# A change to a kernel

A Trainium2 kernel in raw Bass. Each change is traced through the code before it is run; then its result is given, and at the end why.

## The inputs

From the reference program:

~~~python
D_MODEL = 1024
BATCH = 1
SEQ = 512
DEPTH = 2
DEC_BATCH = 1
DEC_SEQ = 512
PAST_LEN = 128
N_MIXERS = 2
N_POOL_LAYERS = (DEPTH + 1) // 2
N_ATTN_LAYERS = DEPTH // 2
POOL_WINDOWS = (2, 4, 8, 16)
N_POOL_GROUPS = len(POOL_WINDOWS)
POOL_GROUP_DIM = D_MODEL // N_POOL_GROUPS
HEAD_DIM = 128
N_HEADS = D_MODEL // HEAD_DIM
N_KV_HEADS = 2
GQA_GROUP = N_HEADS // N_KV_HEADS
QKV_DIM = (N_HEADS + 2 * N_KV_HEADS) * HEAD_DIM
ROPE_AXIS_DIM = HEAD_DIM // 2
ROPE_THETA = 10000.0
GRID_W = 64
Q_BLOCK = 128
D_FF = int(math.ceil(8 * D_MODEL / 3 / 256) * 256)
EPS = 1e-6
kernel_name = "hybrid_pool_gqa_axialrope_encoder"
_drawn_inputs = setup_inputs
def setup_inputs(seed: int = 0) -> dict:
    key = jax.random.key(seed)
    ks = jax.random.split(key, 16)
    f32 = jnp.float32
    nrm = lambda k, shape, s: jax.random.normal(k, shape, f32) * s
    return {
        "x_prompt": nrm(ks[0], (BATCH, SEQ, D_MODEL), 1.0),
        "x_sample": nrm(ks[1], (DEC_BATCH, DEC_SEQ, D_MODEL), 1.0),
        "norm_mix": 1.0 + nrm(ks[2], (DEPTH, D_MODEL), 0.05),
        "norm_ffn": 1.0 + nrm(ks[3], (DEPTH, D_MODEL), 0.05),
        "pool_w": nrm(ks[4], (N_POOL_LAYERS, N_POOL_GROUPS, POOL_GROUP_DIM, POOL_GROUP_DIM), POOL_GROUP_DIM ** -0.5),
        "pool_b": nrm(ks[5], (N_POOL_LAYERS, N_POOL_GROUPS, POOL_GROUP_DIM), 0.02),
        "pool_scale": 1.0 + nrm(ks[6], (N_POOL_LAYERS, D_MODEL), 0.1),
        "attn_w_qkv": nrm(ks[7], (N_ATTN_LAYERS, D_MODEL, QKV_DIM), D_MODEL ** -0.5),
        "attn_q_gain": 1.0 + nrm(ks[8], (N_ATTN_LAYERS, HEAD_DIM), 0.05),
        "attn_k_gain": 1.0 + nrm(ks[9], (N_ATTN_LAYERS, HEAD_DIM), 0.05),
        "attn_w_o": nrm(ks[10], (N_ATTN_LAYERS, N_HEADS * HEAD_DIM, D_MODEL), (N_HEADS * HEAD_DIM) ** -0.5),
        "ffn_w_gate_up": nrm(ks[11], (DEPTH, D_MODEL, 2 * D_FF), D_MODEL ** -0.5),
        "ffn_w_down": nrm(ks[12], (DEPTH, D_FF, D_MODEL), D_FF ** -0.5),
    }
def setup_inputs(seed=0):
    import zlib
    import numpy as np
    out = dict(_drawn_inputs(seed))
    spreads = {}
    factors = {'attn_q_gain': 8.0, 'attn_k_gain': 8.0}
    for name, (base, spread) in spreads.items():
        noise = np.random.default_rng([zlib.crc32(name.encode()), seed]).standard_normal(out[name].shape)
        drawn = base * np.exp(spread * noise) if base else spread * noise
        out[name] = __import__('jax').numpy.asarray(drawn.astype(out[name].dtype))
    for name, factor in factors.items():
        out[name] = (out[name] * factor).astype(out[name].dtype)
    return out
~~~

## The kernel

This version passes the check below. Parts that the changes do not touch are left out, as marked.

~~~python
from contextlib import ExitStack
import concourse.bass as bass
from concourse import mybir
F32 = mybir.dt.float32
F32R = mybir.dt.float32r
ALU = mybir.AluOpType
ACT = mybir.ActivationFunctionType
AX = mybir.AxisListType
P = 128
D = 1024
KC = D // P
T = 512
NB = 2
# ... lines 14 to 17 left out
HEADS, KVH, HD = 8, 2, 128
# ... lines 19 to 23 left out
UNIT = 1024
RAW = 3
RING = 6
U_POOL = 0
U_FFN0 = U_POOL + 2
N_FFN = NG * 3 * GF
N_QKV = 2 * KVH + HEADS
U_QKV = U_FFN0 + N_FFN
U_WO = U_QKV + NB * N_QKV
U_FFN1 = U_WO + NB * KC
U_END = U_FFN1 + N_FFN
U_FFN = (U_FFN0, U_FFN1)
N_TILE = NG * GF * NB
N_DOWN = NG * KC * NB
BODIES = 2
# ... lines 39 to 48 stand in the diff
def build(nc, x_prompt, x_sample, norm_mix, norm_ffn, pool_w, pool_b, pool_scale, w_qkv, q_gain,
          k_gain, w_o, w_gu, w_down, rope_cos, rope_sin, edge_tab, y_prompt, y_sample):
    with ExitStack() as ctx:
        base = (nc.sbuf_base + 31) // 32 * 32
        top = [base]
# ... lines 54 to 67 left out
        k_hi = at("k_hi", [P, KVH, NB * T], F32R, o_act)
        k_lo = at("k_lo", [P, KVH, NB * T], F32R, o_act + 8192)
        v_hi = at("v_hi", [P, NB * T // P, KVH * HD], F32R, o_act + 16384)
        v_lo = at("v_lo", [P, NB * T // P, KVH * HD], F32R, o_act + 24576)
# ... lines 72 to 74 left out
        w_hi_t = at("w_hi_t", [P, RING, UNIT], F32R, o_ring)
        w_lo_t = at("w_lo_t", [P, RING, UNIT], F32R, o_ring + RING * UNIT * 4)
# ... lines 77 to 81 left out
        h_hi = {k: [half_hi[b if k < 3 else 1 - b] for b in range(NB)] for k in range(4)}
        h_lo = {k: [half_lo[b if k < 3 else 1 - b] for b in range(NB)] for k in range(4)}
        qg, rot, qsq, cos_t, sin_t = tmp[0:2], tmp[2:4], tmp[4:6], tmp[6], tmp[7]
        vec_in = at("vec_in", [N_VEC, P], F32, o_tmp)
        q_store = [at(f"q_store{i}", [P, HEADS // 2, NB * T], F32, o_ring + i * RING * UNIT * 4 + 2 * UNIT * 4)
# ... lines 87 to 90 left out
        qs_hi = at("qs_hi", [P, 2, T], F32R, o_h + 24576)
        qs_lo = at("qs_lo", [P, 2, T], F32R, o_h + 28672)
        o_hi = [at("o_hi0", [P, HEADS, T], F32R, o_h + 32768), at("o_hi1", [P, HEADS, T], F32R, o_h)]
        o_lo = [at("o_lo0", [P, HEADS, T], F32R, o_h + 49152), at("o_lo1", [P, HEADS, T], F32R, o_h + 16384)]
# ... lines 95 to 103 left out
        bank = [ctx.enter_context(nc.psum_tensor(f"bank{i}", [P, T], F32)) for i in range(8)]
        b_gate, b_up, b_down = bank[0:2], bank[2:4], bank[4:8]
        b_score, b_out, b_turn, b_side = bank[0:2], bank[2], bank[3:6], bank[6:8]
# ... lines 107 to 114 left out
        w_hi, w_lo = sem("w_hi"), sem("w_lo")
# ... lines 116 to 123 left out
        proj_done, p_sq, p_gain, p_ms, p_sqrt = sem("proj_done"), sem("p_sq"), sem("p_gain"), sem("p_ms"), sem("p_sqrt")
        rot_in = [sem("rot_in0"), sem("rot_in1")]
        p_r, p_cos, p_sin, p_sum, p_fin, p_hi, p_done = (sem("p_r"), sem("p_cos"), sem("p_sin"), sem("p_sum"),
                                                        sem("p_fin"), sem("p_hi"), sem("p_done"))
        v_half = sem("v_half")
        v_filled, v_hi_done, v_lo_done, tables_in = sem("v_filled"), sem("v_hi_done"), sem("v_lo_done"), sem("tables_in")
        a_qhi, a_q, s_filled, a_max, a_exp = sem("a_qhi"), sem("a_q"), sem("s_filled"), sem("a_max"), sem("a_exp")
        a_rinv, a_prob, pt_filled, a_pthi, a_ptlo = sem("a_rinv"), sem("a_prob"), sem("pt_filled"), sem("a_pthi"), sem("a_ptlo")
        o_filled, o_copied = sem("o_filled"), sem("o_copied")
        o0_pool_hi, o0_pool = sem("o0_pool_hi"), sem("o0_pool")
        o0_hi, o0_split, o1_hi, o1_split = sem("o0_hi"), sem("o0_split"), sem("o1_hi"), sem("o1_split")
        wo_filled, wo_added = sem("wo_filled"), sem("wo_added")
        y_turned, y_act, y_dve, y_out = sem("y_turned"), sem("y_act"), sem("y_dve"), sem("y_out")
        block = ctx.enter_context(nc.Block())
        def tok(b):
            return slice(b * T, (b + 1) * T)
        def slot(u):
            if U_QKV <= u < U_FFN1:
                return (u - U_QKV) % 2
            if u >= U_FFN1:
                return (u - U_FFN1) % RING
            return (u - U_FFN0) % RING
# ... lines 146 to 155 left out
        def _(sp):
            def load_unit(u, src, shape, w_lo_before=None):
                if w_lo_before is not None:
                    sp.wait_ge(w_lo, w_lo_before)
                elif u >= RAW:
                    sp.wait_ge(w_lo, u - RAW + 1)
# ... lines 162 to 226 left out
            def rotate(p):
                sp.wait_ge(p_gain, p + 1)
# ... lines 229 to 259 left out
        def wait_unit_used(eng, i):
            b, j = i // N_QKV, i % N_QKV
            if i >= NB * N_QKV:
                eng.wait_ge(wo_filled, i - NB * N_QKV + 1)
            elif j == 2:
                eng.wait_ge(v_half, b + 1)
            elif j == 3:
                eng.wait_ge(v_filled, 2 * (b + 1))
            else:
                eng.wait_ge(proj_done, N_PROJ * b + (j if j < 2 else j - 2) + 1)
# ... lines 270 to 275 left out
        def _(pe):
            def product(out, parts, first, last, done=None):
                n = len(parts)
                for i, (w, m) in enumerate(parts):
                    ins = pe.matmul(out, w, m, start=first and i == 0, stop=last and i == n - 1)
                if done is not None:
                    ins.then_inc(done, 1)
            def three(whi, wlo, mhi, mlo):
                return [(whi, mhi), (whi, mlo), (wlo, mhi)]
# ... lines 285 to 293 left out
            for q in range(2 * NB * T // P):
                i, half = q // 2, q % 2
# ... lines 296 to 302 left out
                for c in range(4):
                    ins = pe.transpose(b_down[q % 4][:, c * P:(c + 1) * P],
                                       xin[:, i, (4 * half + c) * P:(4 * half + c + 1) * P], ident[:, :])
                ins.then_inc(x_turned, 1)
# ... lines 307 to 309 left out
            for b in range(NB):
                for g in range(4):
                    pe.wait_ge(w_lo, g // 2 + 1)
                    pe.wait_ge(m_lo, KC * b + 2 * g + 2)
                    for m in range(2):
# ... lines 315 to 320 left out
                        parts = []
# ... lines 322 to 326 left out
                        product(b_down[q % 4][:, :], parts, True, True, m_filled)
            def gate_up_half(layer, g, c, b, up, t, norm=None, n=None):
                u = gu_unit(layer, g, c, up)
                parts = []
                out = (b_up if up else b_gate)[t % 2]
                for k in range(KC):
                    whi, wlo = w_chunk(u, k)
                    hk = 2 * layer + 1
                    parts = three(whi, wlo, h_hi[hk][b][:, k, :], h_lo[hk][b][:, k, :])
                    if norm is not None:
                        pe.wait_ge(n_lo, (norm - 1) * 16 + KC * b + k + 1)
                    product(out[:, :], parts, k == 0, k == KC - 1,
                            None if k < KC - 1 else (up_done if up else gate_done))
            def tile(layer, g, t, j=None, norm=None, between=None):
                c, b = t % 2, t // 2
                n = N_TILE * layer + 4 * g + t
                step = 0 if j is None else j * (4 * BODIES)
                ustep = 0 if j is None else j * (6 * BODIES)
                if 4 * g + t >= 2:
                    pe.wait_ge(prod_done, step + n - 1)
                for up in range(2):
                    if b == 0:
                        pe.wait_ge(w_lo, ustep + gu_unit(layer, g, c, up) + 1)
                    gate_up_half(layer, g, c, b, up, t, norm if up == 0 and c == 0 else None)
                    if between is not None and up == 0:
                        between()
            def down_bank(layer, g, b, m, j=None):
                i = KC * b + m
                q = N_DOWN * layer + 16 * g + i
                step = 0 if j is None else j * (16 * BODIES)
                if 16 * g + i >= 4:
                    pe.wait_ge(down_added, step + q - 3)
                parts = []
                for c in range(GF):
                    whi, wlo = w_chunk(down_unit(layer, g, c), m)
                    parts += three(whi, wlo, act_hi[:, g % 2, c, tok(b)], act_lo[:, g % 2, c, tok(b)])
                product(b_down[i % 4][:, :], parts, True, True, down_filled)
            def down(layer, g, j=None):
                tstep = 0 if j is None else j * (4 * BODIES)
                ustep = 0 if j is None else j * (6 * BODIES)
                pe.wait_ge(w_lo, ustep + down_unit(layer, g, 1) + 1)
# ... lines 368 to 383 left out
            def down_last(layer, inside):
                g = NG - 1
                pe.wait_ge(w_lo, down_unit(layer, g, 1) + 1)
                pe.wait_ge(act_lo_done, N_TILE * (layer + 1))
                for b in range(NB):
                    for m in range(KC):
                        down_bank(layer, g, b, m)
                        if b == 1 and m == 2 and inside is not None:
                            inside()
# ... lines 393 to 457 stand in the diff
                    r = 4 * a + sc
                    if r >= 3:
                        pe.wait_ge(a_ptlo, r - 2)
                    for i in range(4):
                        ins = pe.transpose(b_turn[r % 3][:, i * P:(i + 1) * P], prob[:, i, sc * P:(sc + 1) * P],
                                           ident[:, :])
                    ins.then_inc(pt_filled, 1)
            def attend(a):
                b, kv = a // 8, a % 8 // 4
                if a >= 1:
                    pe.wait_ge(o_copied, a)
                for sc in range(4):
                    pe.wait_ge(a_ptlo, 4 * a + sc + 1)
# ... lines 471 to 521 stand in the diff
                    mean_square(3, 0, bank[1])
            swiglu(1, 3, lambda: mean_square(3, 1, b_down[0]))
            down_last(1, None)
            for q in range(2 * NB * T // P):
                i, half = q // 2, q % 2
                if q % 8 == 0:
                    pe.wait_ge(down_added, N_DOWN * 2 - 8 + q)
                if q >= 4:
                    if half == 0:
# ... lines 531 to 533 left out
                for c in range(4):
                    ins = pe.transpose(bank[q % 4][:, c * P:(c + 1) * P],
                                       x[:, 4 * half + c, i * P:(i + 1) * P], ident[:, :])
                ins.then_inc(y_turned, 1)
        @block.scalar
        def _(act):
            def split_hi(u, step=None):
                if step is None:
                    act.wait_ge(raw_in[u % RAW], 16 * (u // RAW + 1))
                else:
                    act.wait_ge(raw_in[u % RAW], step * (16 * 6 * BODIES // RAW) + 16 * (u // RAW + 1))
                nc.scalar.copy(w_hi_t[:, slot(u), :], raw[:, u % RAW, :]).then_inc(w_hi, 1)
            def square(k, r, ready):
# ... lines 547 to 555 left out
                nc.scalar.activation(dst[:, :], x[:, c, tok(b)], ACT.Square).then_inc(n_sq, 1)
# ... lines 557 to 560 left out
            def norm_hi(k, b, c):
                i = 16 * (k - 1) + KC * b + c
                act.wait_ge(n_full, i + 1)
                nc.scalar.copy(h_hi[k][b][:, c, :], full[i % 2][:, :]).then_inc(n_hi, 1)
            for i in range(NB * T // P):
                act.wait_ge(x_turned, 2 * i + 1)
                nc.scalar.copy(x[:, 0:4, i * P:(i + 1) * P],
                               b_down[(2 * i) % 4][:, :].rearrange("p (c t) -> p c t", c=4)).then_inc(x_copied_act, 1)
# ... lines 569 to 595 left out
            for i in range(16):
                b, c = i // KC, i % KC
                act.wait_ge(m_full, i + 1)
                nc.scalar.copy(h_hi[0][b][:, c, :], full[i % 2][:, :]).then_inc(m_hi, 1)
# ... lines 600 to 615 left out
            root(1, 1, b_down[0])
            for c in range(KC):
                norm_hi(1, 1, c)
            def silu(layer, g, t, j=None):
                i = 4 * g + t
                n = N_TILE * layer + i
                step = 0 if j is None else j * (4 * BODIES)
                act.wait_ge(gate_done, step + n + 1)
                if i >= 2:
                    act.wait_ge(prod_done, step + n - 1)
                nc.scalar.activation(silu_t[t % 2][:, :], b_gate[t % 2][:, :], ACT.Silu).then_inc(silu_done, 1)
            def hidden_hi(layer, g, t, j=None):
                c, b = t % 2, t // 2
                step = 0 if j is None else j * (4 * BODIES)
                act.wait_ge(prod_done, step + N_TILE * layer + 4 * g + t + 1)
                nc.scalar.copy(act_hi[:, g % 2, c, tok(b)], full[t % 2][:, :]).then_inc(act_hi_done, 1)
            def group(layer, g, j=None):
                tstep = 0 if j is None else j * (4 * BODIES)
                dstep = 0 if j is None else j * (16 * BODIES)
                for t in range(4):
                    silu(layer, g, t, j)
                    hidden_hi(layer, g, t, j)
                    if t >= 2:
                        act.wait_ge(up_done, tstep + N_TILE * layer + 4 * g + t + 1)
                        for up in range(2):
                            u = gu_unit(layer, g, t - 2, up) + RING
                            if u < U_FFN[layer] + N_FFN or (layer == 0 and slot(u) < 2):
# ... lines 643 to 663 left out
            def gain(p, src):
# ... lines 665 to 669 left out
                g = V_KG if p % N_PROJ < KVH else V_QG
                nc.scalar.activation(qsq[p % 2][:, :], src[:, :], ACT.Square).then_inc(p_sq, 1)
                nc.scalar.activation(qg[p % 2][:, :], src[:, :], ACT.Copy,
                                     scale=vec[:, g:g + 1]).then_inc(p_gain, 1)
            def head_root(p, src):
                act.wait_ge(p_ms, p + 1)
                key = p % N_PROJ < KVH
                nc.scalar.activation(qsq[p % 2][:, :], src[:, :], ACT.Sqrt,
                                     bias=epst[:, 0:1] if key else epst[:, 1:2],
                                     scale=1.0 / HD if key else 1.0).then_inc(p_sqrt, 1)
                if key:
                    b, j = p // N_PROJ, p % N_PROJ
                    act.wait_ge(p_fin, KVH * b + j + 1)
                    nc.scalar.copy(k_hi[:, j, tok(b)], rot[p % 2][:, :]).then_inc(p_hi, 1)
            def split_next(i):
                if U_QKV + i + 2 < U_FFN1:
                    wait_unit_used(act, i)
                    split_hi(U_QKV + i + 2)
            def values_hi(b, banks):
                for t in range(2):
                    act.wait_ge(v_filled, 2 * b + t + 1)
                    nc.scalar.copy(v_hi[:, 4 * b + 2 * t:4 * b + 2 * t + 2, :],
                                   banks[t][:, :].rearrange("p (t f) -> p t f", t=2)).then_inc(v_hi_done, 1)
            gain(0, b_gate[0])
            split_next(0)
            root(2, 1, b_down[3])
            for c in range(4):
                norm_hi(2, 1, c)
            gain(1, b_gate[1])
# ... lines 699 to 706 stand in the diff
            for p in range(2, N_PROJ):
                gain(p, b_gate[p % 2])
# ... lines 709 to 717 stand in the diff
                        act.wait_ge(pt_filled, 4 * a)
                    else:
                        act.wait_ge(proj_done, N_PROJ)
                    nc.scalar.activation(prob[:, i, :], b_score[s % 2][:, :], ACT.Exp, bias=nmax[:, s % 8:s % 8 + 1],
                                         accum_out=rsum[:, s % 8:s % 8 + 1]).then_inc(a_exp, 1)
            def x_attn(c, b):
                act.wait_ge(wo_added, KC * b + c + 1)
                if c == 0 and b == 0:
                    act.wait_ge(p_cos, NB * N_PROJ)
                    act.wait_ge(p_done, NB * N_PROJ)
            def beside(kind, n):
                if kind == "p":
                    if n not in (N_PROJ, N_PROJ + KVH):
                        head_root(n - 1, b_side[1])
# ... lines 732 to 744 stand in the diff
                    act.wait_ge(pt_filled, r + 1)
# ... lines 746 to 761 stand in the diff
            act.wait_ge(o_copied, 16)
            for h in range(HEADS):
                nc.scalar.copy(o_hi[1][:, h, :], q_of(h, 1)).then_inc(o1_hi, 1)
            for r in range(7):
                square(3, r, x_attn)
            split_next(unit_of("w", 7))
            square(3, 7, x_attn)
            split_next(unit_of("w", 8))
            root(3, 0, bank[1])
            for c in range(KC):
                norm_hi(3, 0, c)
                square(3, 8 + c, x_attn)
                split_next(unit_of("w", 9 + c))
            for i in range(RING):
                split_hi(U_FFN1 + i)
            root(3, 1, b_down[0])
# ... lines 778 to 780 left out
            for i in range(NB * T // P):
                act.wait_ge(y_turned, 2 * i + 1)
                nc.scalar.copy(yout[:, i, 0:512], bank[(2 * i) % 4][:, :]).then_inc(y_act, 1)
        @block.vector
        def _(dve):
            def split_lo(u, step=None):
                dve.wait_ge(w_hi, u + 1 if step is None else step * (6 * BODIES) + u + 1)
                nc.vector.tensor_tensor(w_lo_t[:, slot(u), :], raw[:, u % RAW, :],
                                        w_hi_t[:, slot(u), :].bitcast(F32), ALU.subtract).then_inc(w_lo, 1)
# ... lines 790 to 792 left out
            def norm_full(k, b, c):
# ... lines 794 to 798 left out
                nc.vector.scalar_tensor_tensor(full[i % 2][:, :], x[:, c, tok(b)], vec[:, g:g + 1], stat[b][:, :],
                                               ALU.mult, ALU.mult).then_inc(n_full, 1)
            def norm_lo(k, b, c):
                i = 16 * (k - 1) + KC * b + c
                dve.wait_ge(n_hi, i + 1)
# ... lines 804 to 813 stand in the diff
                norm_lo(k, b, KC - 1)
            dve.wait_ge(vec_turned, 1)
            nc.vector.tensor_copy(vec[:, 0:N_VEC], bank[0][:, 0:N_VEC]).then_inc(vec_ready, 1)
            dve.wait_ge(vec_ready, 1)
            nc.vector.tensor_tensor(vec[:, V_BS:V_BS + KC], vec[:, V_PB:V_PB + KC], vec[:, V_PS:V_PS + KC],
                                    ALU.mult).then_inc(vec_ready, 1)
            for i in range(NB * T // P):
                dve.wait_ge(x_turned, 2 * i + 2)
                nc.vector.tensor_copy(x[:, 4:8, i * P:(i + 1) * P],
                                      b_down[(2 * i + 1) % 4][:, :].rearrange("p (c t) -> p c t", c=4)
                                      ).then_inc(x_copied_dve, 1)
            steps = [0]
            def chain(ins):
                steps[0] += 1
                ins.then_inc(m_step, 1)
                dve.wait_ge(m_step, steps[0])
            def row(b, c):
# ... lines 831 to 833 left out
                nc.vector.scalar_tensor_tensor(hp[i % 4][:, PAD:PAD + T], x[:, c, tok(b)],
# ... lines 835 to 845 left out
            def pooled_lo(b, c):
                i = KC * b + c
                dve.wait_ge(m_hi, i + 1)
                nc.vector.tensor_tensor(h_lo[0][b][:, c, :], full[i % 2][:, :], h_hi[0][b][:, c, :].bitcast(F32),
# ... lines 850 to 852 left out
            for b in range(NB):
# ... lines 854 to 858 left out
                for pair in range(4):
# ... lines 860 to 867 left out
                    elif b >= 1:
# ... lines 869 to 881 left out
            def hidden(layer, g, t, j=None):
# ... lines 883 to 885 left out
                step = 0 if j is None else j * (4 * BODIES)
                dve.wait_ge(silu_done, step + n + 1)
                dve.wait_ge(up_done, step + n + 1)
                if i >= 2:
                    dve.wait_ge(act_lo_done, step + n - 1)
# ... lines 891 to 894 left out
                dve.wait_ge(act_hi_done, step + n + 1)
# ... lines 896 to 898 left out
            def add_down(layer, g, i, j=None):
                q = N_DOWN * layer + 16 * g + i
                step = 0 if j is None else j * (16 * BODIES)
                dve.wait_ge(down_filled, step + q + 1)
                xc = x[:, i % KC, tok(i // KC)]
                nc.vector.tensor_tensor(xc, b_down[i % 4][:, :], xc, ALU.add).then_inc(down_added, 1)
            def group(layer, g, j=None):
                for t in range(4):
                    hidden(layer, g, t, j)
                    if t >= 2:
                        for up in range(2):
                            u = gu_unit(layer, g, t - 2, up) + RING
                            if u < U_FFN[layer] + N_FFN or (layer == 0 and slot(u) < 2):
# ... lines 912 to 928 left out
            norm_batch(2, 0, before=lambda c: add_down(0, NG - 1, KC + c))
            def rope(p):
                s, b, j = p % 2, p // N_PROJ, p % N_PROJ
                dve.wait_ge(p_sqrt, p + 1)
                nc.vector.reciprocal(qsq[s][:, :], qsq[s][:, :]).then_inc(p_r, 1)
                dve.wait_ge(rot_in[s], 64 * (p // 2 + 1))
                dve.wait_ge(tables_in, 32)
                nc.vector.tensor_tensor(rot[s][:, :], rot[s][:, :], sin_t[:, :], ALU.mult).then_inc(p_sin, 1)
                dve.wait_ge(p_cos, p + 1)
                dve.wait_ge(p_sin, p + 1)
                nc.vector.tensor_tensor(qg[s][:, :], qg[s][:, :], rot[s][:, :], ALU.add).then_inc(p_sum, 1)
                dve.wait_ge(p_sum, p + 1)
                dve.wait_ge(p_r, p + 1)
                if j < KVH:
                    nc.vector.tensor_tensor(rot[s][:, :], qg[s][:, :], qsq[s][:, :], ALU.mult).then_inc(p_fin, 1)
                    dve.wait_ge(p_hi, KVH * b + j + 1)
                    nc.vector.tensor_tensor(k_lo[:, j, tok(b)], rot[s][:, :], k_hi[:, j, tok(b)].bitcast(F32),
                                            ALU.subtract).then_inc(p_done, 1)
                else:
                    nc.vector.tensor_tensor(q_of(j - KVH, b), qg[s][:, :], qsq[s][:, :], ALU.mult).then_inc(p_done, 1)
            def split_next(i):
                if U_QKV + i + 2 < U_FFN1:
                    split_lo(U_QKV + i + 2)
            def values_lo(b, banks):
                for t in range(2):
                    dve.wait_ge(v_hi_done, 2 * b + t + 1)
                    tt = slice(4 * b + 2 * t, 4 * b + 2 * t + 2)
                    nc.vector.tensor_tensor(v_lo[:, tt, :], banks[t][:, :].rearrange("p (t f) -> p t f", t=2),
                                            v_hi[:, tt, :].bitcast(F32), ALU.subtract).then_inc(v_lo_done, 1)
            split_next(0)
# ... lines 959 to 961 left out
                if c >= 1:
                    norm_lo(2, 1, c - 1)
            split_next(1)
            for c in range(5, KC):
# ... lines 966 to 973 stand in the diff
            for p in range(2, N_PROJ):
# ... lines 975 to 981 stand in the diff
                    dve.wait_ge(a_prob, s - 7)
                nc.vector.tensor_reduce(nmax[:, s % 8:s % 8 + 1], b_score[s % 2][:, :], AX.X, ALU.max,
                                        negate=True).then_inc(a_max, 1)
            def normalise(s):
                dve.wait_ge(a_exp, s + 1)
                col = slice(s % 8, s % 8 + 1)
                nc.vector.reciprocal(rinv[:, col], rsum[:, col]).then_inc(a_rinv, 1)
# ... lines 989 to 1000 stand in the diff
                nc.vector.tensor_tensor(xc, b_side[w % 2][:, :], xc, ALU.add).then_inc(wo_added, 1)
            def beside(kind, n):
                if kind == "p":
                    if n not in (N_PROJ, N_PROJ + KVH):
                        rope(n - 1)
                    split_next(unit_of("p", n))
                elif kind == "v":
                    rope(11)
# ... lines 1009 to 1018 stand in the diff
                    dve.wait_ge(a_pthi, r + 1)
# ... lines 1020 to 1030 stand in the diff
                        nc.vector.tensor_tensor(o_lo[0][:, h, :], q_of(h, 0), o_hi[0][:, h, :].bitcast(F32),
                                                ALU.subtract).then_inc(o0_split, 1)
            for h in range(HEADS):
                dve.wait_ge(o1_hi, h + 1)
                nc.vector.tensor_tensor(o_lo[1][:, h, :], q_of(h, 1), o_hi[1][:, h, :].bitcast(F32),
                                        ALU.subtract).then_inc(o1_split, 1)
            add_wo(7)
            split_next(unit_of("w", 7))
            add_wo(8)
            split_next(unit_of("w", 8))
            inverse(3, 0)
            norm_full(3, 0, 0)
            for c in range(1, KC):
# ... lines 1044 to 1046 left out
                split_next(unit_of("w", 8 + c))
# ... lines 1048 to 1058 left out
        def _(pool):
# ... lines 1060 to 1081 left out
            def chain(ins):
                steps[0] += 1
                ins.then_inc(m_pstep, 1)
                pool.wait_ge(m_pstep, steps[0])
            def add_mixed(q):
                b, c = q // KC, q % KC
                pool.wait_ge(m_scaled, q + 1)
                nc.gpsimd.tensor_tensor(out=x[:, c, tok(b)], in0=x[:, c, tok(b)], in1=silu_t[q % 2][:, :],
                                        op=ALU.add).then_inc(m_x, 1)
            for b in range(NB):
                for pair in range(4):
# ... lines 1093 to 1097 left out
                    window_sums(nc.gpsimd, hp[(KC * b + 2 * pair + 1) % 4], bufs, pair + 1, chain,
                                final=lambda ins: ins.then_inc(m_psum, 1))
# ... lines 1100 to 1107 left out
                add_squares(1, r)
            for r in range(16):
                add_squares(2, r)
            def times_cos(p):
                pool.wait_ge(rot_in[p % 2], 64 * (p // 2 + 1))
# ... lines 1113 to 1119 stand in the diff
                if a == 0:
                    pool.wait_ge(proj_done, N_PROJ)
                    pool.wait_ge(v_filled, 2)
                if a >= 2:
                    pool.wait_ge(s_filled, 4 * (a - 1))
                src = q_of(a % 8, a // 8)
                nc.gpsimd.tensor_scalar(qs_hi[:, a % 2, :], src, 1.0, 0.0, ALU.mult, ALU.add).then_inc(a_qhi, 1)
# ... lines 1127 to 1136 stand in the diff
                if a == 8:
                    pool.wait_ge(proj_done, NB * N_PROJ)
                    pool.wait_ge(o_copied, 8)
                    for h in range(4):
                        nc.gpsimd.tensor_scalar(o_hi[0][:, h, :], q_of(h, 0), 1.0, 0.0, ALU.mult,
                                                ALU.add).then_inc(o0_pool_hi, 1)
                        pool.wait_ge(o0_pool_hi, h + 1)
                        nc.gpsimd.tensor_tensor(out=o_lo[0][:, h, :], in0=q_of(h, 0),
                                                in1=o_hi[0][:, h, :].bitcast(F32), op=ALU.subtract
                                                ).then_inc(o0_pool, 1)
            for r in range(16):
                add_squares(3, r)
def window_sums(eng, src, bufs, levels, chain, final=None):
    lo, hi, cur = 1, TP, src
    for level in range(levels):
# ... lines 1152 to 1158 left out
        ins = eng.tensor_tensor(out=dst[:, lo:hi], in0=a, in1=b, op=ALU.add)
        if level == levels - 1 and final is not None:
            final(ins)
        else:
            chain(ins)
        cur = dst
    return cur
def tables():
# ... lines 1167 to 1177 left out
    for g, w in enumerate(WINDOWS):
# ... lines 1179 to 1185 left out
def kernel(**inputs):
# ... lines 1187 to 1192 left out
    for name, a in [(n, np.ascontiguousarray(inputs[n])) for n in _INS] + [
            ("rope_cos", cos), ("rope_sin", sin), ("edge_tab", edge)]:
        arrays[f"in_{name}"] = a
        args.append(nc.dram_tensor(f"in_{name}", a.shape, mybir.dt.from_np(a.dtype), kind="ExternalInput").ap())
    for name in ("y_prompt", "y_sample"):
        args.append(nc.dram_tensor(f"out_{name}", (1, T, D), F32, kind="ExternalOutput").ap())
# ... lines 1199 to 1201 left out
~~~

## The check

Each version is built for the chip and then run in the instruction-level simulator with its race detector on. The run must end, and the outputs must be finite and agree with the reference within bounds. A version can fail by a data race, a semaphore race, a deadlock, NaN or inf, wrong values, a read of memory that it has not written, or a refusal by the build. The simulator fills memory that was never written with NaN and refuses most reads of bytes that still belong to an earlier tile.

## Change 1, to the kernel above

~~~diff
--- before.py
+++ after.py
@@ -39,10 +39,9 @@
 LOOPS = (NG - 2) // BODIES
 FIRST_PEELED = 1 + LOOPS * BODIES
 N_PROJ = KVH + HEADS
-BESIDE = {0: [("p", 10), ("p", 11)], 1: [("v", 1)], 2: [("p", 12)], 3: [("p", 13), ("p", 14)], 4: [("p", 15)],
-          5: [("p", 16), ("p", 17)], 6: [("p", 18)], 7: [("p", 19)], 8: []}
-for _a in range(9, 16):
-    BESIDE[_a] = [("w", _a - 9)]
+BESIDE = {-1: [("p", 10)], 0: [("p", 11)], 1: [("v", 1)], 2: [("p", 12)], 3: [("p", 13)], 4: [("p", 14)],
+          5: [("p", 15)], 6: [("p", 16), ("p", 17)], 7: [("p", 18), ("p", 19)], 8: [("s", 19)]}
+BESIDE |= {a: [("w", a - 9)] for a in range(9, 16)}
 V_MIX, V_FFN, V_PB, V_PS, V_QG, V_KG = 0, 16, 32, 40, 48, 49
 N_VEC = 50
 V_BS = 50
@@ -393,65 +392,69 @@
             mean_square(1, 0, bank[3])
             swiglu(0, 1, lambda: mean_square(1, 1, b_down[0]))
             down_last(0, lambda: mean_square(2, 0, bank[1]))
-            def project(p, out, bank_free):
+            def project(p, out, bank_free, quarter=None):
                 b, u = p // N_PROJ, U_QKV + unit_of("p", p)
-                if p > 0 and bank_free is not None:
-                    pe.wait_ge(p_gain, bank_free)
-                pe.wait_ge(w_lo, u + 1)
-                for k in range(KC):
+                if quarter in (None, 0):
+                    if bank_free > 0:
+                        pe.wait_ge(p_gain, bank_free)
+                    pe.wait_ge(w_lo, u + 1)
+                for k in range(KC) if quarter is None else range(2 * quarter, 2 * quarter + 2):
                     whi, wlo = w_chunk(u, k)
                     if p == 0:
                         pe.wait_ge(n_lo, 16 + k + 1)
                     product(out[:, :], three(whi, wlo, h_hi[2][b][:, k, :], h_lo[2][b][:, k, :]),
                             k == 0, k == KC - 1, proj_done if k == KC - 1 else None)
+                    if k == 1 and p > 0 and p not in (KVH, N_PROJ + KVH):
+                        if p <= N_PROJ:
+                            head_square(p - 1, b_up[(p - 1) % 2], p - 2)
+                        else:
+                            head_square(p - 1, b_side[1], p - 1)
             def head_square(p, out, bank_free):
                 pe.wait_ge(p_sq, p + 1)
                 if bank_free > 0:
                     pe.wait_ge(p_sqrt, bank_free)
                 pe.matmul(out[:, :], ones[:, :], qsq[p % 2][:, :], start=True, stop=True).then_inc(p_ms, 1)
-            def values(b, banks, after_first=None):
-                for half in range(2):
-                    u = U_QKV + N_QKV * b + 2 + half
+            def values(b, banks, quarter):
+                half = quarter // 2
+                u = U_QKV + N_QKV * b + 2 + half
+                if quarter % 2 == 0:
                     pe.wait_ge(w_lo, u + 1)
-                    for t in range(4):
-                        parts = []
-                        for k in range(4 * half, 4 * half + 4):
-                            c0 = (k % 4) * 256
-                            hh = h_hi[2][b][:, k, t * P:(t + 1) * P]
-                            hl = h_lo[2][b][:, k, t * P:(t + 1) * P]
-                            wh, wl = w_hi_t[:, slot(u), c0:c0 + 256], w_lo_t[:, slot(u), c0:c0 + 256]
-                            parts += [(hh, wh), (hh, wl), (hl, wh)]
-                        out = banks[t // 2][:, (t % 2) * 256:(t % 2) * 256 + 256]
-                        for i, (w, m) in enumerate(parts):
-                            ins = pe.matmul(out, w, m, start=half == 0 and t % 2 == 0 and i == 0,
-                                            stop=half == 1 and i == len(parts) - 1, skip_group_check=True)
-                        if half == 0 and t == 3:
-                            ins.then_inc(v_half, 1)
-                        if half == 1 and t % 2 == 1:
-                            ins.then_inc(v_filled, 1)
-                    if half == 0 and after_first is not None:
-                        after_first()
-            project(0, b_gate[0], None)
+                for t in range(2 * (quarter % 2), 2 * (quarter % 2) + 2):
+                    parts = []
+                    for k in range(4 * half, 4 * half + 4):
+                        c0 = (k % 4) * 256
+                        hh = h_hi[2][b][:, k, t * P:(t + 1) * P]
+                        hl = h_lo[2][b][:, k, t * P:(t + 1) * P]
+                        wh, wl = w_hi_t[:, slot(u), c0:c0 + 256], w_lo_t[:, slot(u), c0:c0 + 256]
+                        parts += [(hh, wh), (hh, wl), (hl, wh)]
+                    out = banks[t // 2][:, (t % 2) * 256:(t % 2) * 256 + 256]
+                    for i, (w, m) in enumerate(parts):
+                        ins = pe.matmul(out, w, m, start=half == 0 and t % 2 == 0 and i == 0,
+                                        stop=half == 1 and i == len(parts) - 1, skip_group_check=True)
+                    if half == 0 and t == 3:
+                        ins.then_inc(v_half, 1)
+                    if half == 1 and t % 2 == 1:
+                        ins.then_inc(v_filled, 1)
+            project(0, b_gate[0], 0)
             mean_square(2, 1, b_down[3])
-            project(1, b_gate[1], None)
-            head_square(0, b_up[0], 0)
-            values(0, b_down[0:2], lambda: head_square(1, b_up[1], 0))
+            project(1, b_gate[1], 0)
+            for quarter in range(4):
+                values(0, b_down[0:2], quarter)
+                if quarter == 1:
+                    head_square(1, b_up[1], 0)
             for p in range(2, N_PROJ):
                 project(p, b_gate[p % 2], p - 1)
-                if p >= 3:
-                    head_square(p - 1, b_up[(p - 1) % 2], p - 2)
-            head_square(N_PROJ - 1, b_up[1], N_PROJ - 2)
-            def scores(a):
+            def score(a, i):
                 b, kv = a // 8, a % 8 // 4
-                pe.wait_ge(a_q, a + 1)
-                for i in range(4):
-                    s = 4 * a + i
-                    if s >= 2:
-                        pe.wait_ge(a_exp, s - 1)
-                    c = slice(i * P, (i + 1) * P)
-                    product(b_score[s % 2][:, :],
-                            three(qs_hi[:, a % 2, c], qs_lo[:, a % 2, c], k_hi[:, kv, tok(b)], k_lo[:, kv, tok(b)]),
-                            True, True, s_filled)
+                if i == 0:
+                    pe.wait_ge(a_q, a + 1)
+                s = 4 * a + i
+                if s >= 2:
+                    pe.wait_ge(a_exp, s - 1)
+                c = slice(i * P, (i + 1) * P)
+                product(b_score[s % 2][:, :],
+                        three(qs_hi[:, a % 2, c], qs_lo[:, a % 2, c], k_hi[:, kv, tok(b)], k_lo[:, kv, tok(b)]),
+                        True, True, s_filled)
             def turn_probs(a):
                 pe.wait_ge(a_prob, 4 * a + 4)
                 for sc in range(4):
@@ -471,51 +474,57 @@
                     t, c = 4 * b + sc, slice(kv * HD, (kv + 1) * HD)
                     product(b_out[:, :], three(v_hi[:, t, c], v_lo[:, t, c], pt_hi[:, sc, :], pt_lo[:, sc, :]),
                             sc == 0, sc == 3, o_filled if sc == 3 else None)
-            def project_out(w):
+            def project_out(w, quarter=None):
                 b, u = w // KC, U_WO + w
-                pe.wait_ge(w_lo, u + 1)
-                if w >= 2:
-                    pe.wait_ge(wo_added, w - 1)
-                else:
-                    pe.wait_ge(p_sqrt, NB * N_PROJ)
-                if w == 0:
-                    pe.wait_ge(o0_pool, 4)
-                    pe.wait_ge(o0_split, 4)
-                for k in range(HEADS):
+                if quarter in (None, 0):
+                    pe.wait_ge(w_lo, u + 1)
+                    if w >= 2:
+                        pe.wait_ge(wo_added, w - 1)
+                    else:
+                        pe.wait_ge(p_sqrt, NB * N_PROJ)
+                    if w == 0:
+                        pe.wait_ge(o0_pool, 4)
+                        pe.wait_ge(o0_split, 4)
+                for k in range(HEADS) if quarter is None else range(2 * quarter, 2 * quarter + 2):
                     if w == KC:
                         pe.wait_ge(o1_split, k + 1)
                     whi, wlo = w_chunk(u, k)
                     product(b_side[w % 2][:, :], three(whi, wlo, o_hi[b][:, k, :], o_lo[b][:, k, :]),
                             k == 0, k == HEADS - 1, wo_filled if k == HEADS - 1 else None)
-            def beside(kind, n):
-                if kind == "p":
-                    if n not in (N_PROJ, N_PROJ + KVH):
-                        head_square(n - 1, b_side[1], n - 1)
-                    if n == 12:
-                        pe.wait_ge(v_lo_done, 4)
-                    project(n, b_side[0], n)
-                elif kind == "v":
-                    head_square(11, b_side[1], 11)
-                    pe.wait_ge(p_sqrt, 12)
-                    pe.wait_ge(p_gain, 12)
-                    values(1, b_side)
-                else:
-                    project_out(n)
+            def beside(a, i):
+                pieces = BESIDE[a]
+                for step in range(i * len(pieces), (i + 1) * len(pieces)):
+                    (kind, n), quarter = pieces[step // 4], step % 4
+                    if kind == "p":
+                        if n == 12 and quarter == 0:
+                            pe.wait_ge(v_lo_done, 4)
+                        project(n, b_side[0], n if n > N_PROJ else 0, quarter)
+                    elif kind == "v":
+                        if quarter == 0:
+                            head_square(11, b_side[1], 11)
+                            pe.wait_ge(p_sqrt, 12)
+                            pe.wait_ge(p_gain, 12)
+                        values(1, b_side, quarter)
+                    elif kind == "w":
+                        project_out(n, quarter)
+                    elif quarter == 0:
+                        head_square(n, b_side[1], n)
+            pe.wait_ge(v_lo_done, 2)
+            beside(-1, 0)
+            beside(-1, 1)
             pe.wait_ge(p_sqrt, N_PROJ)
             pe.wait_ge(p_gain, N_PROJ)
-            pe.wait_ge(v_lo_done, 2)
-            scores(0)
+            for i in range(4):
+                score(0, i)
+                if i >= 2:
+                    beside(-1, i)
             for a in range(16):
                 turn_probs(a)
-                if a + 1 < 16:
-                    scores(a + 1)
-                for piece in BESIDE[a][:1]:
-                    beside(*piece)
+                for i in range(4):
+                    beside(a, i)
+                    if a + 1 < 16:
+                        score(a + 1, i)
                 attend(a)
-                for piece in BESIDE[a][1:]:
-                    beside(*piece)
-                if a == 7:
-                    head_square(2 * N_PROJ - 1, b_side[1], 2 * N_PROJ - 1)
             for w in range(7, 16):
                 project_out(w)
                 if w == 9:
@@ -699,8 +708,8 @@
             split_next(1)
             for c in range(4, KC):
                 norm_hi(2, 1, c)
+            split_next(2)
             head_root(0, b_up[0])
-            split_next(2)
             head_root(1, b_up[1])
             values_hi(0, b_down)
             split_next(3)
@@ -709,9 +718,8 @@
                 split_next(unit_of("p", p))
                 if p >= 3:
                     head_root(p - 1, b_up[(p - 1) % 2])
-            head_root(N_PROJ - 1, b_up[1])
-            def exps(a):
-                for i in range(4):
+            def exps(a, tiles=range(4)):
+                for i in tiles:
                     s = 4 * a + i
                     act.wait_ge(a_max, s + 1)
                     if a >= 1:
@@ -732,13 +740,16 @@
                     gain(n, b_side[0])
                     split_next(unit_of("p", n))
                 elif kind == "v":
-                    head_root(11, b_side[1])
                     split_next(N_QKV + 2)
                     values_hi(1, b_side)
                     split_next(N_QKV + 3)
+                elif kind == "s":
+                    head_root(n, b_side[1])
                 else:
                     split_next(unit_of("w", n))
+            head_root(N_PROJ - 1, b_up[1])
             exps(0)
+            beside("p", N_PROJ)
             for a in range(16):
                 for sc in range(4):
                     r = 4 * a + sc
@@ -746,16 +757,17 @@
                     if a >= 1:
                         act.wait_ge(o_filled, a)
                     nc.scalar.copy(pt_hi[:, sc, :], b_turn[r % 3][:, :]).then_inc(a_pthi, 1)
+                if BESIDE[a][0][0] == "v":
+                    head_root(11, b_side[1])
                 if a + 1 < 16:
-                    exps(a + 1)
-                for piece in BESIDE[a][:1]:
+                    exps(a + 1, range(2))
+                for piece in BESIDE[a][:-1]:
                     beside(*piece)
+                if a + 1 < 16:
+                    exps(a + 1, range(2, 4))
+                beside(*BESIDE[a][-1])
                 act.wait_ge(o_filled, a + 1)
                 nc.scalar.copy(q_of(a % 8, a // 8), b_out[:, :]).then_inc(o_copied, 1)
-                for piece in BESIDE[a][1:]:
-                    beside(*piece)
-                if a == 7:
-                    head_root(2 * N_PROJ - 1, b_side[1])
                 if a == 8:
                     for h in range(4, HEADS):
                         nc.scalar.copy(o_hi[0][:, h, :], q_of(h, 0)).then_inc(o0_hi, 1)
@@ -804,10 +816,12 @@
                 nc.vector.tensor_tensor(h_lo[k][b][:, c, :], full[i % 2][:, :], h_hi[k][b][:, c, :].bitcast(F32),
                                         ALU.subtract).then_inc(n_lo, 1)
             def norm_batch(k, b, before=None):
+                for c in range(4 if before is not None else 0):
+                    before(c)
                 inverse(k, b)
                 for c in range(KC):
-                    if before is not None:
-                        before(c)
+                    if before is not None and c + 4 < KC:
+                        before(c + 4)
                     norm_full(k, b, c)
                     if c >= 1:
                         norm_lo(k, b, c - 1)
@@ -966,8 +980,8 @@
                 norm_full(2, 1, c)
                 norm_lo(2, 1, c - 1)
             norm_lo(2, 1, KC - 1)
+            split_next(2)
             rope(0)
-            split_next(2)
             rope(1)
             values_lo(0, b_down)
             split_next(3)
@@ -975,7 +989,6 @@
                 split_next(unit_of("p", p))
                 if p >= 3:
                     rope(p - 1)
-            rope(N_PROJ - 1)
             def row_max(s):
                 dve.wait_ge(s_filled, s + 1)
                 if s >= 8:
@@ -989,12 +1002,13 @@
                 dve.wait_ge(a_rinv, s + 1)
                 nc.vector.tensor_scalar(prob[:, s % 4, :], prob[:, s % 4, :], rinv[:, col], None,
                                         ALU.mult).then_inc(a_prob, 1)
-            def softmax(a):
-                row_max(4 * a)
-                for i in range(1, 4):
+            def softmax(a, part):
+                for i in range(2 * part, 2 * part + 2):
                     row_max(4 * a + i)
-                    normalise(4 * a + i - 1)
-                normalise(4 * a + 3)
+                    if i > 0:
+                        normalise(4 * a + i - 1)
+                if part == 1:
+                    normalise(4 * a + 3)
             def add_wo(w):
                 dve.wait_ge(wo_filled, w + 1)
                 xc = x[:, w % KC, tok(w // KC)]
@@ -1009,10 +1023,15 @@
                     split_next(N_QKV + 2)
                     values_lo(1, b_side)
                     split_next(N_QKV + 3)
+                elif kind == "s":
+                    rope(n)
                 else:
                     add_wo(n)
                     split_next(unit_of("w", n))
-            softmax(0)
+            rope(N_PROJ - 1)
+            softmax(0, 0)
+            softmax(0, 1)
+            beside("p", N_PROJ)
             for a in range(16):
                 for sc in range(4):
                     r = 4 * a + sc
@@ -1020,11 +1039,12 @@
                     nc.vector.tensor_tensor(pt_lo[:, sc, :], b_turn[r % 3][:, :], pt_hi[:, sc, :].bitcast(F32),
                                             ALU.subtract).then_inc(a_ptlo, 1)
                 if a + 1 < 16:
-                    softmax(a + 1)
-                for piece in BESIDE[a]:
+                    softmax(a + 1, 0)
+                for piece in BESIDE[a][:-1]:
                     beside(*piece)
-                if a == 7:
-                    rope(2 * N_PROJ - 1)
+                if a + 1 < 16:
+                    softmax(a + 1, 1)
+                beside(*BESIDE[a][-1])
                 if a == 8:
                     for h in range(4, HEADS):
                         dve.wait_ge(o0_hi, h - 3)
@@ -1113,7 +1133,7 @@
                 nc.gpsimd.tensor_tensor(out=qg[p % 2][:, :], in0=qg[p % 2][:, :], in1=cos_t[:, :],
                                         op=ALU.mult).then_inc(p_cos, 1)
             pool.wait_ge(tables_in, 32)
-            for p in range(N_PROJ):
+            for p in range(N_PROJ - 1):
                 times_cos(p)
             def split_q(a):
                 pool.wait_ge(p_done, N_PROJ * (a // 8) + KVH + a % 8 + 1)
@@ -1127,10 +1147,13 @@
                 pool.wait_ge(a_qhi, a + 1)
                 nc.gpsimd.tensor_tensor(out=qs_lo[:, a % 2, :], in0=src, in1=qs_hi[:, a % 2, :].bitcast(F32),
                                         op=ALU.subtract).then_inc(a_q, 1)
+            times_cos(N_PROJ - 1)
             split_q(0)
+            split_q(1)
+            times_cos(N_PROJ)
             for a in range(16):
-                if a + 1 < 16:
-                    split_q(a + 1)
+                if a + 2 < 16:
+                    split_q(a + 2)
                 for kind, n in BESIDE[a]:
                     if kind == "p":
                         times_cos(n)
~~~

### Trace

1. The diff, in order.
 - `BESIDE` is re-tabled: projection 10 moves to key -1, "v" stays at 1, and "s" 19 appears at 8.
 - PE `project` gains quarters and calls `head_square` after k == 1 (b_up, b_side[1]; p_sq, p_sqrt, p_ms). `values` is cut into quarters (v_half, v_filled). `scores` becomes `score(a, i)`, and `beside(a, i)` interleaves the pieces.
 - ACT: `split_next(2)` goes before `head_root(0)`. `exps` takes a tile range. `head_root(11)` leaves "v" and goes before `exps(a + 1, range(2))`.
 - DVE: `norm_batch` hoists four `before` calls, `split_next(2)` moves, and `softmax` is split into parts with pieces between or after.
 - Pool: `split_q` runs two ahead, with `times_cos(9)` and `times_cos(10)` moved.

2. `norm_batch(2, 0, before=...)`: do all eight adds still run once? c = 0..3 run first, then `before(c + 4)` for c = 0..3, so add_down 8..15 run in order. DVE now needs down_filled for i = 11 before `inverse`. On PE, `inside()` follows i = 10, and i = 11 needs down_added at 8 past the group base, met by adds 0..7. The squares feeding that mean are partly left out; the printed order adds no wait by PE on `inverse`.

3. `project` for p = 1: after k == 1 it calls `head_square(0, b_up[0], -1)`, which waits p_sq 1, given by ACT `gain(0)` after proj_done 1. It writes bank 2 while the open group is in bank 1. The Trainium skill confines a `first_mm` clear to the bank written, so the open sum survives. p = 2 is excluded because `head_square(1)` follows quarter 1 of `values`. p = 9 calls `head_square(8, b_up[0], 7)`, with p_sqrt 7 guarding bank 2.

4. `split_next(2)` before `head_root(0)`: ACT waits v_half 1, from `values` quarter 1. Ahead of that PE needs p_sq 1 (from `gain(0)`) and the w_lo of units 0 to 2. Nothing there needs `head_root(0)`, so the order is satisfiable.

5. `values` quarters: half = quarter // 2; t is 0,1 then 2,3. `start` falls at half 0 with t even, once per bank, ahead of its odd t. v_half fires at quarter 1; v_filled fires at quarters 2 and 3. The counts match the former ones.

6. `project(10, b_side[0], 0, quarter)` runs early into bank 6 without a p_gain wait. Its former user is `b_down[2]` of layer 0, read by DVE adds that come before the final n_lo increments `project(0)` waited for. Its weight, unit 12, is split by `split_next(10)` in the p = 8 trip. h of batch 1 is finished by `norm_lo(2, 1, KC - 1)`, ahead on DVE of the `values_lo` whose v_lo_done 2 PE now waits for first. Its `head_square(9, b_up[1], 8)` is in bank 3, and turn_probs enters bank 3 only after p_sqrt 10.

7. Pool `split_q(a + 2)`: slot a % 2 is overwritten after `s_filled >= 4 * (a + 1)`, i.e. score(a) complete. split_q(2) waits 4, which PE reaches before its loop; split_q(8), in trip 6, needs p_done 13, i.e. p = 12 (`rope(12)` runs in trip 3). split_q(15), in trip 13, needs p = 19, roped at trip 8. These are consistent.

8. Trip a = 0. PE: turn_probs(0), quarters of project(11), score(1, 0..3), attend(0). ACT: pt_hi copies, exps(1) in two halves, then beside("p", 11): `head_root(10)`, `gain(11)`, `split_next(13)`. `head_root(10)` is a key head, so it also waits `p_fin` 3, produced by `rope(10)`. DVE reaches that after `softmax(1, 1)`, whose exps ACT has already issued. p_cos 11 comes from `times_cos(10)`, before Pool's loop. This trip completes; a_exp then stands at 8.

9. Trip a = 1, piece ("v", 1). ACT after its four pt_hi copies:
 `if BESIDE[a][0][0] == "v": head_root(11, b_side[1])`, and only then `exps(a + 1, range(2))`.
 Is `head_root(11)` more than a Sqrt? `key = p % N_PROJ < KVH`: 11 % 10 = 1 < 2, so it is a key. The function therefore continues with `act.wait_ge(p_fin, KVH * b + j + 1)`, which is 2 * 1 + 1 + 1 = 4.

10. Who gives the fourth p_fin? It comes from `rope(p)` with j < KVH: p = 0, 1, 10, 11. The fourth is `rope(11)`, whose call is in DVE `beside`, branch `elif kind == "v": rope(11)`.
 DVE order in trip 1: four pt_lo, `softmax(2, 0)`, `BESIDE[1][:-1]` (empty, since there is one piece), `softmax(2, 1)`, then `beside("v", 1)`.
 `softmax(2, 0)` does row_max(8), row_max(9), `normalise(8)`; this last begins `dve.wait_ge(a_exp, s + 1)`, i.e. a_exp 9.

11. Who gives a_exp 9? Only `exps(2, ...)` at s = 8, which stands on ACT behind `head_root(11)`. Hence ACT waits p_fin 4 for DVE, and DVE waits a_exp 9 for ACT.
 Could an earlier call supply either? exps(0) and exps(1) make exactly 8. beside("p", 11) ropes only 10, and p_fin is then 3. The four pt_lo waits are met by copies before `head_root(11)`, so DVE does arrive at normalise(8). p_ms 12 also arrives, because PE quarter 0 issues `head_square(11, b_side[1], 11)` with p_sq 12 and p_sqrt 11 met; so ACT does arrive at the p_fin wait.

12. Can PE break it? PE gets p_sqrt 12 from the Sqrt itself, runs values quarters, score(2, 0) and score(2, 1), and then score(2, 2), s = 10, waits a_exp 9. PE stalls too. Pool's split_q(4) waits s_filled 12 and never gets it.

13. Remaining places: two-piece trips (6 and 7) map steps 2i, 2i + 1 to quarters correctly, and their head_roots are query heads with no p_fin wait. "s" at a = 8 pairs head_square(19), head_root(19) and rope(19), with times_cos(19) in trip 7.

14. Weighing: the banks and counts examined hold, but the ACT/DVE cycle in trip 1 rests wholly on printed lines and occurs on every schedule. The forecast is that the run stops there, before any output is written.

Verdict before the run: it deadlocks (chance of passing: 3 in 100).

### Result

The version deadlocked.

~~~text
DeadlockException: Deadlock detected!
simulate(): machine quiescent with 46 timeline(s) still parked — deadlock:
  core 0 I-10550: parked on SemWait { wait: SyncWait { sync_type: semaphore, id: 171, ant_name: Some("s_filled"), wait_mode: sem_ge_imm, wait_value: Some(12), wait_reg: None }, receive_overhead_ns: 35 }
  core 0 I-3170: parked on SemWait { wait: SyncWait { sync_type: semaphore, id: 173, ant_name: Some("a_exp"), wait_mode: sem_ge_imm, wait_value: Some(9), wait_reg: None }, receive_overhead_ns: 29 }
[cut]
~~~

## Trying a fix

Steps 9 to 12 found it: the message's `a_exp` 9 is the missing s = 8 exponential, and `s_filled` 12 is Pool in `split_q(4)`. `rope(11)` must precede `softmax(2, 0)`; delaying `head_root(11)` instead would strand PE at `p_sqrt` 12, before `score(2, 0)`.

~~~diff
--- before.py
+++ after.py
@@ -1020,5 +1020,4 @@
                     split_next(unit_of("p", n))
                 elif kind == "v":
-                    rope(11)
                     split_next(N_QKV + 2)
                     values_lo(1, b_side)
@@ -1039,4 +1038,6 @@
                     nc.vector.tensor_tensor(pt_lo[:, sc, :], b_turn[r % 3][:, :], pt_hi[:, sc, :].bitcast(F32),
                                             ALU.subtract).then_inc(a_ptlo, 1)
+                if BESIDE[a][0][0] == "v":
+                    rope(11)
                 if a + 1 < 16:
                     softmax(a + 1, 0)
~~~

In trip 1 `rope(11)` needs the Sqrt, issued before ACT's `p_fin` wait, and `p_cos` 12 from Pool's trip 0. It then supplies `p_fin` 4, ACT returns `p_hi` 4, and `exps(2, range(2))` can start. Every count stays the same, and rotation 11 still precedes 12. The two-piece trips contain only query heads. Left-out SP ordering and a later race that the stop concealed are the remaining risks; passing is likely. Chance of passing: 88 in 100.

The patched version passed the check.

The run confirms that `rope(11)` ahead of `softmax(2, 0)` breaks the cycle; the patched version was not run on a chip. The fault is cured, with no wait removed or loosened. The try's "must precede `softmax(2, 0)`" is too strict: by the printed waits `rope(11)` need only precede `normalise(8)`, since `row_max(8)` and `row_max(9)` wait for nothing behind ACT's `p_fin` wait. Given up is an order: in trip 1 `row_max(8)` and `row_max(9)` now stand behind the whole key rotation on DVE. ACT's `exps(2, range(2))` already stood behind the `p_fin` wait in change 1. The same helper in trip 0, `head_root(10)`, needs no mend: it follows both halves of `exps(1)`.

## Why change 1 failed

The deciding rule comes from the code: each engine takes its waits in order, so a call moved forward carries its inner waits with it, and the producer of what it awaits must not stand behind work that the call now precedes.

Before the change, two orders protected these lines: ACT and DVE both reached head 11 inside `beside`, after the softmax work of head 2, and PE issued all of `scores(2)` before the "v" piece.

A chip would hang as well: the Trainium skill's page on debugging hangs lists unsatisfiable semaphore waits as a cause. On a chip, not run.

The trace in hindsight. The forecast was right. Steps 9 to 12 decided it, and they hold. Step 3's "given by ACT `gain(0)` after proj_done 1" rests on a wait in left-out lines, as does part of step 2, which says so; step 6's unit 12 rests on the unprinted `unit_of`. The patched version keeps the edits of steps 2 to 7 and passes, which settles in the simulator the doubts about the early bank 6, the quarters and the two-ahead `split_q`. No run tested any of those edits alone.

To carry over. When a call is moved ahead of another on one engine's queue, list every wait inside the helper for those arguments, branches such as `if key:` included, and check that neither the producer of each awaited increment nor anything queued ahead of it waits, directly or through another engine, for what the call now precedes.
